# A change to a kernel

A Trainium2 kernel in Tile for eight cores. Each change is traced through the code before it is run; then its result is given, and at the end why.

## The inputs

From the reference program:

~~~python
D_MODEL = 2048
BATCH = 1
SEQ = 512
DEPTH = 1
GRID_W = 64
CTX_LEN = 256
CHUNK = 128
ROWS_PER_CHUNK = CHUNK // GRID_W
MIX_W = D_MODEL
A_WIDTH = MIX_W // 2
A_HEADS = 8
A_HEAD_DIM = A_WIDTH // A_HEADS
B_WIDTH = MIX_W - A_WIDTH
B_HEADS = 4
B_DV = B_WIDTH // B_HEADS
B_DK = B_DV // 2
B_KEY_W = B_HEADS * B_DK
GATE_RANK = 16
GATE_TAU = 16.0
FFN_HIDDEN = -(-8 * D_MODEL // (3 * 256)) * 256
P_IN = 2 * A_WIDTH + 2 * B_KEY_W + 2 * B_WIDTH + 2 * GATE_RANK
EPS = 1e-6
kernel_name = 'hybrid_gmlp_gla_prefix_dit'
_drawn_inputs = setup_float32
def setup_float32(seed: int = 0) -> dict:
    key = jax.random.key(0)
    ks = iter(jax.random.split(key, 32))
    f32 = jnp.float32
    def nrm(shape, scale=1.0):
        return jax.random.normal(next(ks), shape, f32) * scale
    def gain(shape):
        return 1.0 + nrm(shape, 0.05)
    L = DEPTH
    return {
        'x': nrm((BATCH, SEQ, D_MODEL)),
        'c': nrm((BATCH, D_MODEL)),
        'ctx': nrm((BATCH, CTX_LEN, D_MODEL)),
        'c_ctx': nrm((D_MODEL,)),
        'w_mod': nrm((L, D_MODEL, 6 * D_MODEL), 0.5 * D_MODEL ** -0.5),
        'b_mod': nrm((L, 6 * D_MODEL), 0.01),
        'g_pre_mix': gain((L, D_MODEL)),
        'g_post_mix': gain((L, D_MODEL)),
        'g_pre_ffn': gain((L, D_MODEL)),
        'g_post_ffn': gain((L, D_MODEL)),
        'w_in': nrm((L, D_MODEL, P_IN), D_MODEL ** -0.5),
        'gmlp_ln_g': gain((L, A_WIDTH)),
        'gmlp_ln_b': nrm((L, A_WIDTH), 0.01),
        'gmlp_ws': nrm((L, A_HEADS, CHUNK, CHUNK), CHUNK ** -0.5),
        'gmlp_bs': gain((L, A_HEADS, CHUNK)),
        'gla_wd2_fwd': nrm((L, GATE_RANK, B_KEY_W), GATE_RANK ** -0.5),
        'gla_bd_fwd': nrm((L, B_KEY_W), 0.1),
        'gla_wd2_bwd': nrm((L, GATE_RANK, B_KEY_W), GATE_RANK ** -0.5),
        'gla_bd_bwd': nrm((L, B_KEY_W), 0.1),
        'gla_out_g': gain((L, B_WIDTH)),
        'w_out': nrm((L, MIX_W, D_MODEL), MIX_W ** -0.5),
        'w_ffn_in': nrm((L, D_MODEL, 2 * FFN_HIDDEN), D_MODEL ** -0.5),
        'w_ffn_out': nrm((L, FFN_HIDDEN, D_MODEL), FFN_HIDDEN ** -0.5),
    }
def setup_float32(seed=0):
    import zlib
    import numpy as np
    out = dict(_drawn_inputs(seed))
    spreads = {}
    factors = {'ctx': 2.773,
     'c_ctx': 4.233,
     'b_mod': 3.519,
     'g_post_mix': 3.499,
     'g_pre_ffn': 2.853,
     'g_post_ffn': 3.79,
     'gmlp_ln_g': 6.208,
     'gmlp_ln_b': 64.0,
     'gmlp_bs': 6.447,
     'gla_wd2_fwd': 3.473,
     'gla_bd_fwd': 8.0,
     'gla_wd2_bwd': 2.837,
     'gla_bd_bwd': 8.0,
     'gla_out_g': 6.951}
    for name, (base, spread) in spreads.items():
        noise = np.random.default_rng([zlib.crc32(name.encode()), seed]).standard_normal(out[name].shape)
        drawn = base * np.exp(spread * noise) if base else spread * noise
        out[name] = __import__('jax').numpy.asarray(drawn.astype(out[name].dtype))
    for name, factor in factors.items():
        out[name] = (out[name] * factor).astype(out[name].dtype)
    return out
def setup_inputs():
    return {k: jnp.asarray(v).astype(jnp.bfloat16) for k, v in setup_float32(0).items()}
~~~

## The kernel

This version passes the check below. Parts that the changes do not touch are left out, as marked.

~~~python
import contextlib
import numpy as np
import concourse.bass as bass
from concourse import mybir
BF = mybir.dt.bfloat16
F32 = mybir.dt.float32
AF = mybir.ActivationFunctionType
OP = mybir.AluOpType
ORDERED = {mybir.EngineType.Activation, mybir.EngineType.SP, mybir.EngineType.Pool, mybir.EngineType.PE}
RG = [list(range(8))]
D = 2048
KT = 16
EPS = 1e-6
CLAMP = 38.0
HID = 704
DBG = {}
def input_shard_spec():
    return {"w_ffn_out": (None, None, ("core_a", "core_b", "hbm"))}
def _decay_tables():
    t = np.arange(128)
    tabs = np.zeros((128, 2, 640), np.float32)
    for d in range(2):
        def span(lo, hi):
            return ((t >= lo) & (t < hi)).astype(np.float32)
        for i in range(128):
            if d == 0:
                a = span(i + 1, 64) if i < 64 else span(64, i + 1)
                s = (i // 64) * 64
                b = span(i + 1, s + 32) if i < s + 32 else span(s + 32, i + 1)
                iq, ik = span(0, i + 1), span(i + 1, 128)
                m = (i // 32) * 32 + 16
                dd = span(m, i + 1) if i >= m else -span(i + 1, m)
            else:
                a = span(64, i) if i >= 64 else span(i, 64)
                s = (i // 64) * 64
                b = span(s + 32, i) if i >= s + 32 else span(i, s + 32)
                iq, ik = span(i, 128), span(0, i)
                m = (i // 32) * 32 + 16
                dd = span(i, m) if i < m else -span(m, i)
            tabs[:, d, i] = a
            tabs[:, d, 128 + i] = b
# ... lines 42 to 45 left out
def _consts():
    ident = np.eye(128, dtype=np.float32)
    j = np.arange(128)[:, None]
    i = np.arange(128)[None, :]
    maskf = (j <= i).astype(np.float32)
    maskb = (j >= i).astype(np.float32)
# ... lines 52 to 59 left out
C_ID, C_REP, C_TAB = 0, 128, 256
C_TOT = C_TAB + 1280
C_MF = C_TOT + 2
C_W = C_MF + 256
class Mem:
    def __init__(self, pool):
        self.pool, self.n = pool, 0
    def at(self, off, shape, dt, name):
        return self.pool.tile(list(shape), dt, name=name, tag=name, offset=off)
def kernel(tc, ins, outs):
# ... lines 70 to 81 left out
    with tc.sbuf_pool(name="small", bufs=1) as sm, tc.sbuf_pool(name="big", bufs=1) as bigp, \
            tc.psum_pool(name="psum", bufs=8) as pp, contextlib.ExitStack() as order:
        order.enter_context(tc.manual_schedule(engines=ORDERED))
        def ps(shape, dt=F32):
            return pp.tile(list(shape), dt, name="ps", tag="ps")
        def t(shape, dt, name, bufs=None):
            if bufs:
                return sm.tile(list(shape), dt, name=name, tag=name, bufs=bufs)
            return sm.tile(list(shape), dt, name=name, tag=name)
        big = Mem(bigp)
        mm = nc.tensor.matmul
        R1 = 0
        R2 = R1 + 22528
        R3 = R2 + 22528
        R4 = R3 + 24576
        R5 = R4 + 32768
        R6 = R5 + 40960
        R7 = R6 + 16384
        wm2 = big.at(R4, [128, 3, KT, 256], BF, "wm2")
        xT = big.at(R3, [128, KT, 768], BF, "xT")
        win = big.at(R2, [128, KT, 544], BF, "win")
        wug = big.at(R7, [128, KT, 256], BF, "wug")
        wm1 = [[big.at(R5 + 8192 * kh + 4096 * m, [128, 8, 256], BF, "wm1%d%d" % (kh, m)) for m in range(2)] for kh in range(2)]
        PCS = ((0, 4), (4, 8), (8, 12), (12, 14), (14, 16))
        xg = [big.at(R5 + 16384 + 1536 * a, [128, 8, b - a, 96], BF, "xg%d" % q) for q, (a, b) in enumerate(PCS)]
        xown = big.at(R1, [96, D], BF, "xown")
        junk = big.at(R1 + 4096, [96, 1024], BF, "junk")
        junk2 = big.at(R1 + 6144, [96, 1024], BF, "junk2")
        azs = [big.at(R1 + 8192 + 2048 * i, [128, 512], F32, "az%d" % i) for i in range(3)]
        dT = big.at(R1 + 14336, [33, 768], BF, "dT")
        WA = [big.at(R1 + 6144 + 1024 * w, [128, KT, 32], BF, "WA%d" % w) for w in range(2)]
        xsb = [big.at(R1 + 15872 + 192 * a, [128, b - a, 96], BF, "xsb%d" % q) for q, (a, b) in enumerate(PCS)]
        cst = t([128, C_W], BF, "cst")
        rows = t([40, 128], BF, "rows")
        rowb = t([3, 256], BF, "rowb")
        ident = cst[:, C_ID:C_ID + 128]
        tabs = cst[:, C_TAB:C_TAB + 1280].rearrange("p (d m) -> p d m", d=2)
        wmod = ins["w_mod"]
        bmod = ins["b_mod"]
        xd, cd = ins["x"], ins["ctx"]
        wi = ins["w_in"]
        W_D, W_K, W_VV, W_V, W_Q = 0, 32, 160, 288, 416
        def ldw(dst0, n, src, parts=1):
            kn = KT // parts
            for p in range(parts):
                dma(out=win[:, kn * p:kn * p + kn, dst0:dst0 + n], in_=wi[0, 128 * kn * p:128 * kn * (p + 1), src].rearrange("(k p) c -> p k c", p=128))
        def ldm(kh, m):
            dma(out=wm1[kh][m][:], in_=wmod[0, 1024 * kh:1024 * kh + 1024, bass.ds(pid * 256 + 2048 * m, 256)].rearrange("(k p) c -> p k c", p=128))
        adma = nc.scalar.dma_start
        adma(out=win[:, :, W_D:W_D + 32], in_=wi[0, :, 5120:5152].rearrange("(k p) c -> p k c", p=128))
        adma(out=rows[0:16, :], in_=ins["c"][0, :].rearrange("(k p) -> k p", p=128))
        adma(out=rows[16:32, :], in_=ins["c_ctx"][:].rearrange("(k p) -> k p", p=128))
        adma(out=cst[:, 0:256], in_=ctab[:, 0:256])
        dma(out=xown[0:64, :], in_=xd[0, bass.ds(pid * 64, 64), :])
        dma(out=xown[64:96, :], in_=cd[0, bass.ds(pid * 32, 32), :])
        ldm(0, 0)
        ldm(0, 1)
        dma(out=rowb[0:2, :], in_=bmod[0, 0:4096].rearrange("(m c) -> m c", c=2048)[:, bass.ds(pid * 256, 256)])
        dma(out=rowb[2:3, :], in_=ins["g_pre_mix"][:, bass.ds(pid * 256, 256)])
        ldm(1, 0)
        wd2s = t([33, 256], BF, "wd2s")
        nc.vector.memset(wd2s[:], 0.0)
        hcol = bass.ds((pid // 2) * 128, 128)
        dma(out=wd2s[0:16, 0:128], in_=ins["gla_wd2_fwd"][0, :, hcol])
        dma(out=wd2s[16:32, 128:256], in_=ins["gla_wd2_bwd"][0, :, hcol])
        dma(out=wd2s[32:33, 0:128], in_=ins["gla_bd_fwd"][:, hcol])
        dma(out=wd2s[32:33, 128:256], in_=ins["gla_bd_bwd"][:, hcol])
        ldm(1, 1)
        def ldk(q, n):
            dma(out=win[:, 4 * q:4 * q + 4 * n, W_K:W_K + 128], in_=wi[0, 512 * q:512 * q + 512 * n, bass.ds((pid // 2) * 128 + 2560, 128)].rearrange("(k p) c -> p k c", p=128))
        ldk(0, 1)
        ws = t([128, 128], BF, "ws")
        lbrow = t([1, 128], BF, "lbrow")
        bs = t([1, 128], BF, "bs")
        psel = t([32, 4, 128], BF, "psel")
        rowb2 = t([9, 256], BF, "rowb2")
        xres = t([128, 4, 256], BF, "xres")
        wout = t([128, KT, 256], BF, "wout")
        modT = t([128, 8, 8], F32, "modT")
        mpar = t([128, 2, 256], F32, "mpar")
        ssall = t([32, 128], BF, "ssall")
        eps_t = t([128, 1], F32, "eps_t")
        nc.vector.memset(eps_t[:], EPS)
        half_t = t([128, 4], F32, "half_t")
        nc.vector.memset(half_t[:], -0.5)
        ones_t = t([128, 128], BF, "ones_t")
        nc.vector.memset(ones_t[:], 1.0)
        ones = ones_t[:]
        sel4 = t([128, 7], BF, "sel4")
        nc.vector.memset(sel4[:], 0.0)
        nc.vector.memset(sel4[:, 3:4], 1.0)
        def rsqrt(dst, src, n=1):
            nc.gpsimd.tensor_tensor(out=dst, in0=src, in1=half_t[0:src.shape[0], 0:n], op=OP.pow)
        c1 = tc.collective(replica_groups=RG, shared_outs=[modT[:], ssall[:], dT[0:32, :]] + [q[:] for q in xg], sems=8)
        cc = c1.__enter__()
        s_mod, s_ss = cc.sems[0:2]
        s_x = cc.sems[2:7]
        s_d = cc.sems[7]
        nc.vector.memset(dT[32:33, :], 1.0)
        lnexp = lambda: nc.scalar.preload_act_table_set("natural_log_exp_and_others")
        lnexp()
        ss = t([96, 2], F32, "ss")
        nc.scalar.activation(junk[:], xown[:, 0:1024], AF.Square, accum_out=ss[:, 0:1])
        nc.vector.tensor_tensor_reduce(out=junk2[:], in0=xown[:, 1024:2048], in1=xown[:, 1024:2048], scale=1.0, scalar=0.0, op0=OP.mult, op1=OP.add, accum_out=ss[:, 1:2])
        ms = t([96, 1], F32, "ms")
        nc.vector.tensor_tensor(out=ms[:], in0=ss[:, 0:1], in1=ss[:, 1:2], op=OP.add)
        rs = t([96, 1], F32, "rs")
        nc.scalar.activation(rs[:], ms[:], AF.Ln, scale=1.0 / D, bias=eps_t[0:96, :])
        nc.scalar.activation(rs[:], rs[:], AF.Exp, scale=-0.5)
        diag = t([96, 96], BF, "diag")
        nc.vector.tensor_scalar(out=diag[:], in0=ident[0:96, 0:96], scalar1=rs[:], scalar2=None, op0=OP.mult)
        qA = [big.at(R6 + 512 * d, [128, 4, 64], BF, "qA%d" % d) for d in range(2)]
        qB = [big.at(R6 + 1024 + 512 * d, [128, 4, 2, 32], BF, "qB%d" % d) for d in range(2)]
        kA = [big.at(R6 + 2048 + 1024 * d, [128, 4, 128], BF, "kA%d" % d) for d in range(2)]
        kB = [big.at(R6 + 4096 + 2048 * d, [128, 4, 2, 128], BF, "kB%d" % d) for d in range(2)]
        kD = [big.at(R6 + 8192 + 4096 * d, [128, 4, 4, 128], BF, "kD%d" % d) for d in range(2)]
        for d in range(2):
            for z in (kA, kB, kD):
                nc.gpsimd.memset(z[d][:], 0.0)
        pcr = ps([128, 32], BF)
        nc.tensor.transpose(pcr[:], rows[0:32, :], ident[0:32, 0:32])
# ... lines 203 to 205 left out
        pwm = ps([128, 256])
        def warm(n):
            for i in range(n):
                mm(pwm[:], lhsT=ident, rhs=cst[:, 0:256], start=True, stop=True)
# ... lines 210 to 215 left out
        nc.vector.tensor_copy(xsb[0][:], xch[0][:])
        nc.scalar.copy(xsb[1][:], xch[1][:])
        nc.vector.tensor_copy(xsb[2][:], xch[2][:])
        nc.scalar.copy(xsb[3][:], xch[3][:, 0:2, :])
        nc.scalar.copy(xsb[4][:], xch[3][:, 2:4, :])
        def modulate(k):
            R, h = k // 2, k % 2
            q = min(k // 4, 3) + (k >= 14)
            src = xg[q][:, :, k - PCS[q][0], :]
            for (c0, c1_, w, s0, s1) in ((0, 256, 1, 64, 96), (256, 768, 0, 0, 64)):
                dst = xT[:, k, c0:c1_].rearrange("p (r c) -> p r c", r=8)
                sc, sh = modT[:, R, 4 * h + w:4 * h + w + 1], modT[:, R, 4 * h + 2 + w:4 * h + 3 + w]
                if w == 0 or (k > 7 and k not in (8, 12, 14)) or k % 4 == 3:
                    nc.vector.tensor_scalar(out=dst, in0=src[:, :, s0:s1], scalar1=sc, scalar2=sh, op0=OP.mult, op1=OP.add)
                else:
                    nc.scalar.activation(dst, src[:, :, s0:s1], AF.Identity, scale=sc, bias=sh)
        def send_x(q):
            inc = cc.remote_dma_broadcast_einops(xg[q][:].rearrange("p r k c -> p r (k c)"), xsb[q][:].rearrange("p k c -> p (k c)"), remote_sem=s_x[q], repeat="R p f -> S p R f")
            cc.wait_inc(s_x[q], inc, acquire=[xg[q][:]])
        send_x(0)
        prb = ps([128, 2, 4], BF)
        for h in range(2):
            nc.tensor.transpose(prb[:, h, 0:3], rowb[:, 128 * h:128 * h + 128], ident[0:3, 0:3])
        colb = t([128, 2, 3], F32, "colb")
        nc.vector.tensor_copy(colb[:], prb[:, :, 0:3])
        NW = [[[0, 0], [0, 0]], [[0, 0], [5, 0]]]
        pm = [[ps([128, 2]) for h in range(2)] for m in range(2)]
        for kh in range(2):
            for m in (0, 1):
                for h in range(2):
                    warm(NW[kh][m][h])
                    for k in range(8):
                        mm(pm[m][h][:], lhsT=wm1[kh][m][:, k, 128 * h:128 * h + 128], rhs=cs[:, :, 8 * kh + k], start=(kh == 0 and k == 0), stop=(kh == 1 and k == 7))
        msend = t([128, 2, 2, 2], F32, "msend")
        b1 = t([128, 2], F32, "b1")
        nc.vector.tensor_scalar(out=b1[:], in0=colb[:, :, 1], scalar1=1.0, scalar2=None, op0=OP.add)
        for h in range(2):
            nc.vector.tensor_scalar(out=msend[:, h, 1, :], in0=pm[0][h][:], scalar1=colb[:, h, 0:1], scalar2=None, op0=OP.add)
            nc.vector.tensor_scalar(out=msend[:, h, 0, :], in0=pm[1][h][:], scalar1=b1[:, h:h + 1], scalar2=colb[:, h, 2:3], op0=OP.add, op1=OP.mult)
        inc = cc.remote_dma_broadcast_einops(modT[:], msend[:].rearrange("p h s c -> p (h s c)"), remote_sem=s_mod, repeat="R p f -> S p R f")
        cc.wait_inc(s_mod, inc, acquire=[modT[:]])
        send_x(1)
        nc.gpsimd.memset(win[0:1, 4, W_K:W_K + 1], 0.0)
        ldk(1, 1)
        mview = modT[:].rearrange("p R (h s w) -> p (R h) s w", h=2, s=2)
        wdw = win[:, :, W_D:W_D + 32]
        Sbf = t([128, KT, 2], BF, "Sbf")
        nc.vector.tensor_tensor(out=WA[0][:], in0=wdw, in1=mview[:, :, 0, 0].unsqueeze(2).to_broadcast([128, KT, 32]), op=OP.mult)
        nc.gpsimd.tensor_tensor(out=WA[1][:], in0=wdw, in1=mview[:, :, 0, 1].unsqueeze(2).to_broadcast([128, KT, 32]), op=OP.mult)
        nc.vector.tensor_copy(Sbf[:], mview[:, :, 1, :])
        modulate(0)
        pd = ps([32, 98])
        qof = [q for q, (a, b) in enumerate(PCS) for _ in range(a, b)]
        for k in range(KT):
            mm(pd[:, 96:98], lhsT=win[:, k, W_D:W_D + 32], rhs=Sbf[:, k, :], start=(k == 0), stop=(k == KT - 1))
        for (w, lo, hi) in ((0, 0, 64), (1, 64, 96)):
            for k in range(KT):
                mm(pd[:, lo:hi], lhsT=WA[w][:, k, :], rhs=xsb[qof[k]][:, k - PCS[qof[k]][0], lo:hi], start=(k == 0), stop=(k == KT - 1))
        dS = t([32, 2], F32, "dS")
        dsb = t([32, 96], BF, "dsb")
        nc.vector.tensor_copy(dS[:], pd[:, 96:98])
        nc.vector.tensor_scalar(out=dsb[:, 0:64], in0=pd[:, 0:64], scalar1=dS[:, 0:1], scalar2=None, op0=OP.add)
        nc.vector.tensor_scalar(out=dsb[:, 64:96], in0=pd[:, 64:96], scalar1=dS[:, 1:2], scalar2=None, op0=OP.add)
        inc = 0
        for (lo, hi, c0, c1_) in ((0, 64, 256, 768), (64, 96, 0, 256)):
            inc += cc.remote_dma_broadcast_einops(dT[0:32, c0:c1_].rearrange("p (r c) -> p r c", r=8), dsb[:, lo:hi], remote_sem=s_d, repeat="R p f -> S p R f")
        cc.wait_inc(s_d, inc, acquire=[dT[0:32, :]])
        send_x(2)
        nc.gpsimd.memset(win[0:1, 8, W_K:W_K + 1], 0.0)
        ldk(2, 1)
        ldk(3, 1)
        modulate(1)
        modulate(2)
        send_x(3)
        send_x(4)
        nc.gpsimd.memset(cst[0:1, 256:257], 0.0)
        dma(out=cst[:, 256:C_W], in_=ctab[:, 256:C_W])
        ldw(W_Q, 128, bass.ds((pid // 2) * 128 + 2048, 128))
        ldw(W_VV, 128, bass.ds(pid * 128 + 3072, 128))
        dma(out=ws[:], in_=ins["gmlp_ws"][0, bass.ds(pid, 1), :, :].rearrange("o i j -> (o i) j"))
        dma(out=lbrow[:], in_=ins["gmlp_ln_b"][:, bass.ds(pid * 128, 128)])
        dma(out=bs[:], in_=ins["gmlp_bs"][0, bass.ds(pid, 1), :])
        dma(out=psel[:], in_=pstab[bass.ds(pid, 1), :, :, :].rearrange("o a n b -> (o a) n b"))
        ldw(W_V, 128, bass.ds(pid * 128 + 1024, 128))
        dma(out=rowb2[0:4, :], in_=bmod[0, 4096:12288].rearrange("(m c) -> m c", c=2048)[:, bass.ds(pid * 256, 256)])
        for m, nm in enumerate(("g_post_mix", "g_pre_ffn", "g_post_ffn")):
            dma(out=rowb2[4 + m:5 + m, :], in_=ins[nm][:, bass.ds(pid * 256, 256)])
        dma(out=rowb2[7:8, 0:128], in_=ins["gla_out_g"][:, bass.ds(pid * 128, 128)])
        dma(out=rowb2[8:9, 0:128], in_=ins["gmlp_ln_g"][:, bass.ds(pid * 128, 128)])
        dma(out=wug[:, :, 0:128], in_=wi[0, :, bass.ds(pid * 128, 128)].rearrange("(k p) c -> p k c", p=128))
        dma(out=wug[:, :, 128:256], in_=wi[0, :, bass.ds(pid * 128 + 4096, 128)].rearrange("(k p) c -> p k c", p=128))
        dma(out=xres[:], in_=xd[0, :, bass.ds(pid * 256, 256)].rearrange("(t p) c -> p t c", p=128))
        def ldm2(m, k0, k1):
            dma(out=wm2[:, m, k0:k1, :], in_=wmod[0, 128 * k0:128 * k1, bass.ds(pid * 256 + 2048 * (m + 2), 256)].rearrange("(k p) c -> p k c", p=128))
        ldm2(0, 0, KT)
        ldm2(1, 0, KT)
        dma(out=wout[:], in_=ins["w_out"][0, :, bass.ds(pid * 256, 256)].rearrange("(k p) c -> p k c", p=128))
        GOFF = R5
        E1 = [big.at(GOFF + 4096 * d, [128, 4, 4, 128], BF, "E1%d" % d) for d in range(2)]
        EDq = [big.at(GOFF + 8192 + 1024 * d, [128, 4, 128], BF, "EDq%d" % d) for d in range(2)]
        EDk = [big.at(GOFF + 10240 + 1024 * d, [128, 4, 128], BF, "EDk%d" % d) for d in range(2)]
        qD = [big.at(GOFF + 12288 + 1024 * d, [128, 4, 128], BF, "qD%d" % d) for d in range(2)]
        qI = [big.at(GOFF + 14336 + 1024 * d, [128, 4, 128], BF, "qI%d" % d) for d in range(2)]
        kI = [big.at(GOFF + 16384 + 1536 * d, [128, 6, 128], BF, "kI%d" % d) for d in range(2)]
        kIN = [big.at(GOFF + 19456 + 1536 * d, [128, 6, 128], BF, "kIN%d" % d) for d in range(2)]
        scS = [big.at(GOFF + 22528 + 1024 * d, [128, 4, 128], BF, "scS%d" % d) for d in range(2)]
        Sf = [[big.at(GOFF + 28672 + 2048 * d + 512 * n, [128, 128], F32, "Sf%d%d" % (d, n)) for n in range(4)] for d in range(2)]
        Sb = [big.at(GOFF + 25600 + 1024 * d, [128, 4, 128], BF, "Sb%d" % d) for d in range(2)]
        Sc = [big.at(GOFF + 24576 + 512 * d, [128, 128], F32, "Sc%d" % d) for d in range(2)]
        EC = big.at(GOFF + 27648, [128, 2, 2, 128], BF, "EC")
        Dc = [big.at(GOFF + 28672 + 2048 * d, [128, 4, 128], F32, "Dc%d" % d) for d in range(2)]
        la = big.at(GOFF + 32768, [128, 6, 256], BF, "la")
        kT = big.at(GOFF + 35840, [128, 768], BF, "kT")
        vv = big.at(GOFF + 37376, [128, 6, 128], BF, "vv")
        qT = big.at(GOFF + 38912, [128, 512], BF, "qT")
        def proj(w0, c0, c1_):
            p = ps([128, c1_ - c0])
            for k in range(KT):
                mm(p[:], lhsT=win[:, k, w0:w0 + 128], rhs=xT[:, k, c0:c1_], start=(k == 0), stop=(k == KT - 1))
            return p
        for k in range(3, 8):
            modulate(k)
        warm(4)
        pkx_, pkc_ = ps([128, 512]), ps([128, 256])
        def kproj(ka, kb):
            for (pd, c0, c1_) in ((pkc_, 0, 256), (pkx_, 256, 768)):
                for k in range(ka, kb):
                    mm(pd[:], lhsT=win[:, k, W_K:W_K + 128], rhs=xT[:, k, c0:c1_], start=(k == 0), stop=(k == KT - 1))
        pls = [ps([128, 512]) for pr in range(3)]
        zm = big.at(R1 + 4096, [128, 512], F32, "zm")
        def la_pl(pr):
            for c in range(2):
                n = 2 * pr + c
                mm(pls[pr][:, 256 * c:256 * c + 256], lhsT=dT[:, 128 * n:128 * n + 128], rhs=wd2s[:], start=True, stop=True)
        def la_abs(pr):
            nc.scalar.activation(azs[pr][:], pls[pr][:], AF.Abs)
        def la_exp(pr):
            nc.scalar.activation(azs[pr][:], azs[pr][:], AF.Exp, scale=-1.0)
        def la_ln(pr):
            nc.scalar.activation(azs[pr][:], azs[pr][:], AF.Ln, bias=1.0)
            nc.vector.scalar_tensor_tensor(out=la[:, 2 * pr:2 * pr + 2, :].rearrange("p n c -> p (n c)"), in0=pls[pr][:], scalar=0.0, in1=azs[pr][:], op0=OP.min, op1=OP.subtract)
        kproj(0, 4)
        kproj(4, 8)
        for pr in (1, 2, 0):
            la_pl(pr)
        la_abs(1)
        la_abs(2)
        modulate(8)
        la_abs(0)
        la_exp(1)
        for k in range(9, 12):
            modulate(k)
        la_exp(2)
        la_ln(1)
        kproj(8, 12)
        modulate(12)
        modulate(13)
        la_ln(2)
        la_exp(0)
        kproj(12, 14)
        modulate(14)
        modulate(15)
        la_ln(0)
        kproj(14, 16)
        nc.scalar.copy(kT[:, 0:256], pkc_[:])
        nc.vector.tensor_copy(kT[:, 256:768], pkx_[:])
        pk = proj(W_Q, 256, 768)
        nc.vector.tensor_scalar(out=qT[:], in0=pk[:], scalar1=128.0 ** -0.5, scalar2=None, op0=OP.mult)
        pv = ps([128, 2, 128])
        for n in range(2):
            for k in range(KT):
                mm(pv[:, n, :], lhsT=xT[:, k, 128 * n:128 * n + 128], rhs=win[:, k, W_VV:W_VV + 128], start=(k == 0), stop=(k == KT - 1))
        nc.vector.tensor_copy(vv[:, 0:2, :], pv[:])
        tot = t([128, 2, 6], F32, "tot")
        kTv = kT[:].rearrange("p (n i) -> p n i", n=6)
        kx = kTv[:, 2:6, :]
        qx = qT[:].rearrange("p (n i) -> p n i", n=4)
        vg = t([128, 4, 128], F32, "vg")
        def mul(o, a, b):
            nc.vector.tensor_tensor(out=o, in0=a, in1=b, op=OP.mult)
        def e1(d, n):
            pe = ps([128, 512])
            mm(pe[:], lhsT=la[:, 2 + n, 128 * d:128 * d + 128], rhs=tabs[:, d, 0:512], start=True, stop=True)
            nc.scalar.activation(E1[d][:, n, :, :].rearrange("p g i -> p (g i)"), pe[:], AF.Exp)
        def ed(d):
            pdd = ps([128, 4, 128])
            for n in range(4):
                mm(pdd[:, n, :], lhsT=la[:, 2 + n, 128 * d:128 * d + 128], rhs=tabs[:, d, 512:640], start=True, stop=True)
            nc.vector.tensor_scalar(out=Dc[d][:], in0=pdd[:], scalar1=CLAMP, scalar2=-CLAMP, op0=OP.min, op1=OP.max)
            nc.scalar.activation(EDq[d][:], Dc[d][:], AF.Exp)
            nc.scalar.activation(EDk[d][:], Dc[d][:], AF.Exp, scale=-1.0)
        def vtile(n):
            pv = ps([128, 256])
            c0 = 256 + 128 * n
            for k in range(KT):
                mm(pv[:], lhsT=xT[:, k, c0:c0 + 128], rhs=win[:, k, W_VV:W_VV + 256], start=(k == 0), stop=(k == KT - 1))
            nc.vector.tensor_copy(vv[:, 2 + n, :], pv[:, 0:128])
            return lambda: nc.scalar.activation(vg[:, n, :], pv[:, 128:256], AF.Gelu_apprx_tanh)
        def muls(d):
            ql, kl = (64, 0) if d == 0 else (0, 64)
            mul(kI[d][:, 2:6, :], kx, E1[d][:, :, 3, :])
            mul(qI[d][:], qx, E1[d][:, :, 2, :])
            mul(qA[d][:], qx[:, :, ql:ql + 64], E1[d][:, :, 0, ql:ql + 64])
            mul(kA[d][:, :, kl:kl + 64], kx[:, :, kl:kl + 64], E1[d][:, :, 0, kl:kl + 64])
            for b in range(2):
                q0 = 64 * b + (32 if d == 0 else 0)
                k0 = 64 * b + (0 if d == 0 else 32)
                mul(qB[d][:, :, b, :], qx[:, :, q0:q0 + 32], E1[d][:, :, 1, q0:q0 + 32])
                mul(kB[d][:, :, b, k0:k0 + 32], kx[:, :, k0:k0 + 32], E1[d][:, :, 1, k0:k0 + 32])
            mul(qD[d][:], qx, EDq[d][:])
            for b in range(4):
                mul(kD[d][:, :, b, 32 * b:32 * b + 32], kx[:, :, 32 * b:32 * b + 32], EDk[d][:, :, 32 * b:32 * b + 32])
        pt_ = ps([128, 2, 6])
        for d in range(2):
            for n in range(6):
                mm(pt_[:, d, n:n + 1], lhsT=la[:, n, 128 * d:128 * d + 128], rhs=cst[:, C_TOT:C_TOT + 1], start=True, stop=True)
        nc.scalar.activation(tot[:], pt_[:], AF.Exp)
        pc = ps([128, 2, 2, 128])
        for d in range(2):
            for n in range(2):
                mm(pc[:, d, n, :], lhsT=la[:, n, 128 * d:128 * d + 128], rhs=tabs[:, d, 384:512], start=True, stop=True)
        nc.scalar.activation(EC[:], pc[:], AF.Exp)
        for d in range(2):
            mul(kI[d][:, 0:2, :], kTv[:, 0:2, :], EC[:, d, :, :])
        for n in range(4):
            e1(0, n)
        order.close()
        order.enter_context(tc.manual_schedule(engines=ORDERED | {mybir.EngineType.DVE}))
        ed(0)
        for n in range(4):
            e1(1, n)
        ed(1)
        muls(0)
        vact0 = vtile(0)
        muls(1)
        vact1 = vtile(1)
        prb2 = ps([128, 2, 16], BF)
        nc.tensor.transpose(prb2[:, 0, 0:9], rowb2[:, 0:128], ident[0:9, 0:9])
        nc.tensor.transpose(prb2[:, 1, 0:7], rowb2[0:7, 128:256], ident[0:7, 0:7])
        colb2 = t([128, 9, 2], F32, "colb2")
        nc.vector.tensor_copy(colb2[:, 0:7, :].rearrange("p m h -> p h m"), prb2[:, :, 0:7])
        nc.vector.tensor_copy(colb2[:, 7:9, 0], prb2[:, 0, 7:9])
        def trans(d):
            ptr = ps([128, 8, 128], BF)
            need = [0, 1] + ([2, 3, 4] if d == 0 else [3, 4, 5])
            for n in need:
                nc.tensor.transpose(ptr[:, n, :], kI[d][:, n, :], ident)
            lo, hi = need[2], need[4] + 1
            nc.scalar.copy(kIN[d][:, 0:2, :], ptr[:, 0:2, :])
            nc.scalar.copy(kIN[d][:, lo:hi, :], ptr[:, lo:hi, :])
        corder = [[0, 1], [1, 0]]
        xorder = [[0, 1, 2, 3], [3, 2, 1, 0]]
        pkx = []
        def kv(d, n):
            mm(pkx[d][:, n, :], lhsT=kIN[d][:, 2 + n, :], rhs=vv[:, 2 + n, :], start=True, stop=True)
        def ctx_state(d):
            pkc = ps([128, 2, 128])
            for n in range(2):
                mm(pkc[:, n, :], lhsT=kIN[d][:, n, :], rhs=vv[:, n, :], start=True, stop=True)
            pkx.append(ps([128, 4, 128]))
            for n in (0, 1, 2) if d == 0 else (2, 1):
                kv(d, n)
            nc.scalar.copy(Sc[d][:], pkc[:, corder[d][0], :])
            nc.vector.scalar_tensor_tensor(out=Sf[d][xorder[d][0]][:], in0=Sc[d][:], scalar=tot[:, d, corder[d][1]:corder[d][1] + 1], in1=pkc[:, corder[d][1], :], op0=OP.mult, op1=OP.add)
        def state_bf(d, n):
            if d == 0:
                nc.gpsimd.tensor_copy(Sb[d][:, n, :], Sf[d][n][:])
            else:
                nc.scalar.copy(Sb[d][:, n, :], Sf[d][n][:])
        def states(d):
            for ii in range(3):
                n, m = xorder[d][ii:ii + 2]
                nc.vector.scalar_tensor_tensor(out=Sf[d][m][:], in0=Sf[d][n][:], scalar=tot[:, d, 2 + n:3 + n], in1=pkx[d][:, n, :], op0=OP.mult, op1=OP.add)
                state_bf(d, m)
        def scores(d):
            psc = ps([128, 4, 128])
            for n in range(4):
                for b in range(4):
                    mm(psc[:, n, 32 * b:32 * b + 32], lhsT=kD[d][:, n, b, :], rhs=qD[d][:, n, 32 * b:32 * b + 32], start=(n == 0 and b == 0), stop=False)
                for b in range(2):
                    q0 = 64 * b + (32 if d == 0 else 0)
                    mm(psc[:, n, q0:q0 + 32], lhsT=kB[d][:, n, b, :], rhs=qB[d][:, n, b, :], start=False, stop=False)
                ql = 64 if d == 0 else 0
                mm(psc[:, n, ql:ql + 64], lhsT=kA[d][:, n, :], rhs=qA[d][:, n, :], start=False, stop=(n == 3))
            msk = cst[:, C_MF + 128 * d:C_MF + 128 * d + 128].unsqueeze(1).to_broadcast([128, 4, 128])
            nc.vector.tensor_tensor(out=scS[d][:], in0=psc[:], in1=msk, op=OP.mult)
        uT = t([128, 4, 128], BF, "uT")
        gh = t([128, 4, 128], BF, "gh")
        G = t([128, 4, 128], F32, "G")
        pug = {}
        def ug(n, j, k0=0, k1=KT, fill=None):
            if k0 == 0:
                pug[n, j] = ps([128, 128])
            c0 = 256 + 128 * n
            for k in range(k0, k1):
                mm(pug[n, j][:], lhsT=wug[:, k, 128 * j:128 * j + 128], rhs=xT[:, k, c0:c0 + 128], start=(k == 0), stop=(k == KT - 1))
                if fill:
                    next(fill)
        def uact(n):
            nc.scalar.activation(uT[:, n, :], pug[n, 0][:], AF.Gelu_apprx_tanh)
        def gact(n):
            nc.scalar.activation(gh[:, n, :], pug[n, 1][:], AF.Tanh, scale=0.5)
            nc.vector.scalar_tensor_tensor(out=G[:, n, :], in0=gh[:, n, :], scalar=1.0, in1=pug[n, 1][:], op0=OP.add, op1=OP.mult)
        def steps(g, n=100):
            for _ in range(n):
                if next(g, "end") == "end":
                    return
        st = t([128, 4, 6], F32, "st")
        def bn(n):
            nc.vector.bn_stats(st[:, n, :], vg[:, n, :])
        wf = ins["w_ffn_in"]
        wfih = [big.at(r, [128, 8, 2 * HID], BF, "wfi%d" % i) for i, r in enumerate((R1, R2))]
        def ldwfi(h, q, part):
            ks = 1024 * h + 512 * q
            for (o, n, so) in (((0, 352, 0),), ((768, 352, 8 * HID),),
                               ((352, 352, 352),), ((1120, 288, 8 * HID + 352), (704, 64, 8 * HID + 640)))[part]:
                dma(out=wfih[h][:, 4 * q:4 * q + 4, o:o + n], in_=wf[0, ks:ks + 512, bass.ds(pid * HID + so, n)].rearrange("(k p) c -> p k c", p=128))
        def gated_ldwfi(*pieces):
            h, q, part = pieces[0]
            o = (0, 768, 352, 1120)[part]
            nc.gpsimd.memset(wfih[h][0:1, 4 * q:4 * q + 4, o:o + 1], 0.0)
            for p in pieces:
                ldwfi(*p)
# ... lines 539 to 562 left out
        vact2()
        nc.scalar.copy(wsum[:], pws[:])
        state_bf(1, 3)
        states(0)
# ... lines 567 to 570 left out
        bsb = t([128, 128], F32, "bsb")
        nc.scalar.copy(bsb[:], pb[:])
        for tt in range(4):
            nc.scalar.activation(t([128, 256], BF, "nj", bufs=2)[:], xres[:, tt, :], AF.Square, scale=D ** -0.5, accum_out=sums[:, tt, 3:4])
# ... lines 575 to 578 left out
        outgh = t([128, 1], F32, "outgh")
        nc.vector.tensor_scalar(out=outgh[:], in0=colb2[:, 7, 0:1], scalar1=0.5, scalar2=None, op0=OP.mult)
        def vstat(lo, hi):
            for n in range(lo, hi):
                nc.vector.bn_aggr(mv[:, n, :], st[:, n, :])
            nc.vector.tensor_scalar(out=vr[:, lo:hi], in0=mv[:, lo:hi, 1], scalar1=EPS, scalar2=None, op0=OP.add)
            rsqrt(vr2[:, lo:hi], vr[:, lo:hi], hi - lo)
        def vnorm(lo, hi):
            for n in range(lo, hi):
                nc.vector.tensor_scalar(out=vn[:, n, :], in0=vg[:, n, :], scalar1=mv[:, n, 0:1], scalar2=vr2[:, n:n + 1], op0=OP.subtract, op1=OP.mult)
# ... lines 589 to 598 left out
        def mod2(pm_, wt):
            for h in range(2):
                for k in range(KT):
                    mm(pm_[:, h:h + 1], lhsT=wt[:, k, 128 * h:128 * h + 128], rhs=cs[:, 0, k:k + 1], start=(k == 0), stop=(k == KT - 1))
                    if k % 2:
                        yield
        pos = [ps([128, 2, 128]) for i in range(2)]
        sq = big.at(GOFF, [128, 512], BF, "sq")
        pss = ps([4, 128])
        for m in (1, 0):
            for n in (2 * m + 1, 2 * m):
                pon = pos[m][:, n % 2, :]
                for d in range(2):
                    mm(pon, lhsT=vv[:, 2 + n, :], rhs=scS[d][:, n, :], start=(d == 0), stop=False)
                for d in range(2):
                    mm(pon, lhsT=Sb[d][:, n, :], rhs=qI[d][:, n, :], start=False, stop=(d == 1))
# ... lines 615 to 617 left out
        for n in (3, 2, 1, 0):
            mm(pss[:], lhsT=sel4[:, 3 - n:7 - n], rhs=sq[:, 128 * n:128 * n + 128], start=(n == 3), stop=(n == 0))
        ssm = big.at(GOFF + 6144, [4, 128], BF, "ssm")
        nc.vector.tensor_copy(ssm[:], pss[:])
        inc = cc.remote_dma_broadcast_einops(ssall[:], ssm[:], remote_sem=s_ss, repeat="R p f -> S (R p) f")
# ... lines 623 to 631 left out
        def split(col):
            nc.vector.tensor_copy(hl[:, 0, :], col)
            nc.vector.tensor_tensor(out=hl[:, 1, :], in0=col, in1=hl[:, 0, :], op=OP.subtract)
        def row_bcast(dst):
            pb_ = ps([128, 2, 128])
            for h in range(2):
                for i in range(2):
                    mm(pb_[:, h, :], lhsT=hl[:, i, h:h + 1].to_broadcast([128, 128]), rhs=ident, start=(i == 0), stop=(i == 1))
            nc.scalar.copy(dst, pb_[:].rearrange("p h c -> p (h c)"))
        oR = big.at(GOFF + 1024, [128, 4, 128], F32, "oR")
        rb = big.at(GOFF + 3072, [128, 512], F32, "rb")
        psr = [ps([128, 128]), ps([128, 384])]
        pa = [ps([128, 128]), ps([128, 384])]
        def part(p, lo, hi):
            return p[0][:] if lo == 0 else p[1][:, 128 * lo - 128:128 * hi - 128]
        for lo, hi in ((0, 1), (1, 4)):
            for n in range(lo, hi):
# ... lines 649 to 653 left out
        def mix(lo, hi):
            nc.vector.scalar_tensor_tensor(out=a1[:, lo:hi, :], in0=part(pa, lo, hi).rearrange("p (n i) -> p n i", i=128), scalar=colb2[:, 8, 0:1], in1=bsb[:].unsqueeze(1).to_broadcast([128, hi - lo, 128]), op0=OP.mult, op1=OP.add)
        def gate(n):
            nc.vector.tensor_tensor(out=ab[:, n, 0, :], in0=a1[:, n, :], in1=uT[:, n, :], op=OP.mult)
            nc.vector.tensor_tensor(out=ab[:, n, 1, :], in0=oR[:, n, :], in1=G[:, n, :], op=OP.mult)
# ... lines 659 to 696 left out
        def send_y(tt, cc, sem):
            inc = cc.remote_dma_broadcast_einops(yall[tt][:].rearrange("p r s c -> p r (s c)"), ab[:, tt, :, :].rearrange("p s c -> p (s c)"), remote_sem=sem, repeat="R p f -> S p R f")
            cc.wait_inc(sem, inc, acquire=[yall[tt][:]])
        def y_chain(tt, cc, sem_s, sem_h):
# ... lines 701 to 717 left out
            sr = t([128, 4], F32, "sr", bufs=2)
            nc.vector.tensor_reduce(out=sr[:], in_=sg[:, tt, :, :].rearrange("p r f -> p f r"), axis=mybir.AxisListType.X, op=OP.add)
            q = t([128, 2], F32, "q", bufs=2)
            r1, r2 = t([128, 1], F32, "r1", bufs=2), t([128, 1], F32, "r2", bufs=2)
# ... lines 722 to 728 left out
            hb = hbs[tt % 2]
            nc.vector.tensor_scalar(out=hb[:], in0=x1[:, tt, :], scalar1=r2[:], scalar2=None, op0=OP.mult)
            yield
            hs = hss[tt % 2]
# ... lines 733 to 745 left out
            def hmul(pq, off):
                for k in range(KT):
                    mm(pq, lhsT=wfih[k // 8][:, k % 8, off:off + 128], rhs=hall[tt][:, k // 2, k % 2, :], start=(k == 0), stop=(k == KT - 1))
# ... lines 749 to 763 left out
        def send_hid(tt, cc, sem):
            inc = cc.remote_dma_broadcast_einops(hida[tt][:, 0:40, :].rearrange("p (r i) c -> p r (i c)", r=8), hown[tt][:, 0:5, :].rearrange("p i c -> p (i c)"), remote_sem=sem, repeat="R p f -> S p R f")
            for j in range(4):
                inc += cc.remote_dma_broadcast_einops(hida[tt][:, 40 + j, :], hown[tt][64 + 16 * j:80 + 16 * j, 5, :], remote_sem=sem, repeat="R p f -> S (R p) f")
            cc.wait_inc(sem, inc, acquire=[hida[tt][:]])
        c1.__exit__(None, None, None)
        with tc.collective(replica_groups=RG, shared_outs=[sg[:, :, 0:8, :]] + [r[:] for r in yall] + [h[:] for h in hall], sems=12) as cc:
            s_y, s_s, s_h = cc.sems[0:4], cc.sems[4:8], cc.sems[8:12]
            C = [y_chain(tt, cc, s_s[tt], s_h[tt]) for tt in range(4)]
            F = [ffn_in_tile(tt) for tt in range(4)]
            A, A2, B, Q1, Q2, H, T = (lambda tt: next(C[tt]),) * 7
            def AA(tt):
                A(tt)
                A2(tt)
            def Q(tt):
                Q1(tt)
                Q2(tt)
# ... lines 781 to 833 left out
            wm3 = big.at(R7, [128, KT, 256], BF, "wm3")
            nc.gpsimd.memset(wm3[0:1, 0, 0:1], 0.0)
            dma(out=wm3[:], in_=wmod[0, :, bass.ds(pid * 256 + 2048 * 5, 256)].rearrange("(k p) c -> p k c", p=128))
            nc.gpsimd.memset(wfo[0:1, :, 0:1], 0.0)
            wfv = ins["w_ffn_out"][0].rearrange("(r h) c -> r h c", r=8)
            for r in range(8):
# ... lines 840 to 855 left out
        def f_chain(tt, cc, sem_s, sem_o):
# ... lines 857 to 867 left out
            r3 = t([128, 1], F32, "r3", bufs=2)
            nc.vector.tensor_reduce(out=r3[:], in_=sg3[:, tt, :], axis=mybir.AxisListType.X, op=OP.add)
            nc.scalar.activation(r3[:], r3[:], AF.Ln, scale=1.0 / D, bias=eps_t[:])
            nc.scalar.activation(r3[:], r3[:], AF.Exp, scale=-0.5)
# ... lines 872 to 881 left out
        with tc.collective(replica_groups=RG, shared_outs=[sg3[:]] + [h[:] for h in hida] + [o[:] for o in ofin], sems=13) as cc:
# ... lines 883 to 889 left out
            O = [f_chain(tt, cc, s_3[tt], s_o[tt:tt + 1] if tt < 3 else s_o[3:5]) for tt in range(4)]
# ... lines 891 to 895 left out
~~~

## The check

Each version is built for the chip and then run in the instruction-level simulator with its race detector on. The run must end, and the outputs must be finite and agree with the reference within bounds. A version can fail by a data race, a semaphore race, a deadlock, NaN or inf, wrong values, a read of memory that it has not written, or a refusal by the build. The simulator fills memory that was never written with NaN and refuses most reads of bytes that still belong to an earlier tile. Tile gives a tile its slot at its first write; tiles of one tag take their slots in the order in which the code first writes them, while other ready work may be reordered; a deadlock over slots is found when the kernel is built.

## Change 1, to the kernel above

~~~diff
--- before.py
+++ after.py
@@ -139,6 +139,7 @@
         dma(out=rowb[0:2, :], in_=bmod[0, 0:4096].rearrange("(m c) -> m c", c=2048)[:, bass.ds(pid * 256, 256)])
         dma(out=rowb[2:3, :], in_=ins["g_pre_mix"][:, bass.ds(pid * 256, 256)])
         ldm(1, 0)
+        ldm(1, 1)
         wd2s = t([33, 256], BF, "wd2s")
         nc.vector.memset(wd2s[:], 0.0)
         hcol = bass.ds((pid // 2) * 128, 128)
@@ -146,7 +147,6 @@
         dma(out=wd2s[16:32, 128:256], in_=ins["gla_wd2_bwd"][0, :, hcol])
         dma(out=wd2s[32:33, 0:128], in_=ins["gla_bd_fwd"][:, hcol])
         dma(out=wd2s[32:33, 128:256], in_=ins["gla_bd_bwd"][:, hcol])
-        ldm(1, 1)
         def ldk(q, n):
             dma(out=win[:, 4 * q:4 * q + 4 * n, W_K:W_K + 128], in_=wi[0, 512 * q:512 * q + 512 * n, bass.ds((pid // 2) * 128 + 2560, 128)].rearrange("(k p) c -> p k c", p=128))
         ldk(0, 1)
@@ -257,13 +257,18 @@
         send_x(1)
         nc.gpsimd.memset(win[0:1, 4, W_K:W_K + 1], 0.0)
         ldk(1, 1)
+        ldk(2, 1)
+        order.close()
+        order.enter_context(tc.manual_schedule(engines=ORDERED | {mybir.EngineType.DVE}))
         mview = modT[:].rearrange("p R (h s w) -> p (R h) s w", h=2, s=2)
         wdw = win[:, :, W_D:W_D + 32]
         Sbf = t([128, KT, 2], BF, "Sbf")
         nc.vector.tensor_tensor(out=WA[0][:], in0=wdw, in1=mview[:, :, 0, 0].unsqueeze(2).to_broadcast([128, KT, 32]), op=OP.mult)
         nc.gpsimd.tensor_tensor(out=WA[1][:], in0=wdw, in1=mview[:, :, 0, 1].unsqueeze(2).to_broadcast([128, KT, 32]), op=OP.mult)
         nc.vector.tensor_copy(Sbf[:], mview[:, :, 1, :])
-        modulate(0)
+        for k in range(4):
+            modulate(k)
+        warm(14)
         pd = ps([32, 98])
         qof = [q for q, (a, b) in enumerate(PCS) for _ in range(a, b)]
         for k in range(KT):
@@ -281,11 +286,8 @@
             inc += cc.remote_dma_broadcast_einops(dT[0:32, c0:c1_].rearrange("p (r c) -> p r c", r=8), dsb[:, lo:hi], remote_sem=s_d, repeat="R p f -> S p R f")
         cc.wait_inc(s_d, inc, acquire=[dT[0:32, :]])
         send_x(2)
-        nc.gpsimd.memset(win[0:1, 8, W_K:W_K + 1], 0.0)
-        ldk(2, 1)
+        nc.gpsimd.memset(win[0:1, 12, W_K:W_K + 1], 0.0)
         ldk(3, 1)
-        modulate(1)
-        modulate(2)
         send_x(3)
         send_x(4)
         nc.gpsimd.memset(cst[0:1, 256:257], 0.0)
@@ -333,9 +335,8 @@
             for k in range(KT):
                 mm(p[:], lhsT=win[:, k, w0:w0 + 128], rhs=xT[:, k, c0:c1_], start=(k == 0), stop=(k == KT - 1))
             return p
-        for k in range(3, 8):
+        for k in range(4, 8):
             modulate(k)
-        warm(4)
         pkx_, pkc_ = ps([128, 512]), ps([128, 256])
         def kproj(ka, kb):
             for (pd, c0, c1_) in ((pkc_, 0, 256), (pkx_, 256, 768)):
@@ -377,15 +378,6 @@
         modulate(15)
         la_ln(0)
         kproj(14, 16)
-        nc.scalar.copy(kT[:, 0:256], pkc_[:])
-        nc.vector.tensor_copy(kT[:, 256:768], pkx_[:])
-        pk = proj(W_Q, 256, 768)
-        nc.vector.tensor_scalar(out=qT[:], in0=pk[:], scalar1=128.0 ** -0.5, scalar2=None, op0=OP.mult)
-        pv = ps([128, 2, 128])
-        for n in range(2):
-            for k in range(KT):
-                mm(pv[:, n, :], lhsT=xT[:, k, 128 * n:128 * n + 128], rhs=win[:, k, W_VV:W_VV + 128], start=(k == 0), stop=(k == KT - 1))
-        nc.vector.tensor_copy(vv[:, 0:2, :], pv[:])
         tot = t([128, 2, 6], F32, "tot")
         kTv = kT[:].rearrange("p (n i) -> p n i", n=6)
         kx = kTv[:, 2:6, :]
@@ -411,17 +403,21 @@
                 mm(pv[:], lhsT=xT[:, k, c0:c0 + 128], rhs=win[:, k, W_VV:W_VV + 256], start=(k == 0), stop=(k == KT - 1))
             nc.vector.tensor_copy(vv[:, 2 + n, :], pv[:, 0:128])
             return lambda: nc.scalar.activation(vg[:, n, :], pv[:, 128:256], AF.Gelu_apprx_tanh)
-        def muls(d):
-            ql, kl = (64, 0) if d == 0 else (0, 64)
+        def mulk(d):
+            kl = 0 if d == 0 else 64
             mul(kI[d][:, 2:6, :], kx, E1[d][:, :, 3, :])
+            mul(kA[d][:, :, kl:kl + 64], kx[:, :, kl:kl + 64], E1[d][:, :, 0, kl:kl + 64])
+            for b in range(2):
+                k0 = 64 * b + (0 if d == 0 else 32)
+                mul(kB[d][:, :, b, k0:k0 + 32], kx[:, :, k0:k0 + 32], E1[d][:, :, 1, k0:k0 + 32])
+        def mulq(d):
+            ql = 64 if d == 0 else 0
             mul(qI[d][:], qx, E1[d][:, :, 2, :])
             mul(qA[d][:], qx[:, :, ql:ql + 64], E1[d][:, :, 0, ql:ql + 64])
-            mul(kA[d][:, :, kl:kl + 64], kx[:, :, kl:kl + 64], E1[d][:, :, 0, kl:kl + 64])
             for b in range(2):
                 q0 = 64 * b + (32 if d == 0 else 0)
-                k0 = 64 * b + (0 if d == 0 else 32)
                 mul(qB[d][:, :, b, :], qx[:, :, q0:q0 + 32], E1[d][:, :, 1, q0:q0 + 32])
-                mul(kB[d][:, :, b, k0:k0 + 32], kx[:, :, k0:k0 + 32], E1[d][:, :, 1, k0:k0 + 32])
+        def muld(d):
             mul(qD[d][:], qx, EDq[d][:])
             for b in range(4):
                 mul(kD[d][:, :, b, 32 * b:32 * b + 32], kx[:, :, 32 * b:32 * b + 32], EDk[d][:, :, 32 * b:32 * b + 32])
@@ -435,19 +431,30 @@
             for n in range(2):
                 mm(pc[:, d, n, :], lhsT=la[:, n, 128 * d:128 * d + 128], rhs=tabs[:, d, 384:512], start=True, stop=True)
         nc.scalar.activation(EC[:], pc[:], AF.Exp)
+        nc.scalar.copy(kT[:, 0:256], pkc_[:])
+        nc.vector.tensor_copy(kT[:, 256:768], pkx_[:])
         for d in range(2):
             mul(kI[d][:, 0:2, :], kTv[:, 0:2, :], EC[:, d, :, :])
         for n in range(4):
             e1(0, n)
-        order.close()
-        order.enter_context(tc.manual_schedule(engines=ORDERED | {mybir.EngineType.DVE}))
+        mulk(0)
+        pk = proj(W_Q, 256, 768)
+        nc.vector.tensor_scalar(out=qT[:], in0=pk[:], scalar1=128.0 ** -0.5, scalar2=None, op0=OP.mult)
         ed(0)
         for n in range(4):
             e1(1, n)
+        mulq(0)
         ed(1)
-        muls(0)
+        muld(0)
+        pv = ps([128, 2, 128])
+        for n in range(2):
+            for k in range(KT):
+                mm(pv[:, n, :], lhsT=xT[:, k, 128 * n:128 * n + 128], rhs=win[:, k, W_VV:W_VV + 128], start=(k == 0), stop=(k == KT - 1))
+        nc.vector.tensor_copy(vv[:, 0:2, :], pv[:])
+        mulk(1)
+        mulq(1)
+        muld(1)
         vact0 = vtile(0)
-        muls(1)
         vact1 = vtile(1)
         prb2 = ps([128, 2, 16], BF)
         nc.tensor.transpose(prb2[:, 0, 0:9], rowb2[:, 0:128], ident[0:9, 0:9])
~~~

### Trace

1. The diff, hunk by hunk.
 - Hunks 1 and 2: `ldm(1, 1)` moves ahead of the `wd2s` memset and its loads. It touches `wm1[1][1]`.
 - Hunk 3: `ldk(2, 1)` moves up behind `ldk(1, 1)` (win k 8..11, columns 32..159). The schedule context is closed and reopened with DVE ordered. `modulate(0..3)` come before `pd`, and `warm(14)` is added on `pwm`.
 - Hunk 4: the gate memset moves from `win[0:1, 8, ...]` to `win[0:1, 12, ...]`, and `modulate(1)` and `modulate(2)` leave.
 - Hunk 5: the modulate loop is `range(4, 8)`, and `warm(4)` goes.
 - Hunk 6: the `kT` copies, the `W_Q` projection with `qT`, and the context `pv` with `vv[:, 0:2]` leave their old places.
 - Hunk 7: `muls` splits into `mulk`, `mulq` and `muld`.
 - Hunk 8: the removed pieces return in a new order around `e1` and `ed`. The old `order.close()` pair is dropped.

2. `ldm(1, 1)`: it fills `wm1[1][1]` at R5+12288..16384. The first reader is the `pm` loop at kh=1, m=1, far below. The `wd2s` loads are first read in `la_pl`. The bytes are disjoint from `wd2s`, so only queue order changes.

3. `ldk` and the gates. `ldk(q, 1)` writes `win[:, 4q:4q+4, 32:160]`.
 - q=2 writes k 8..11, and no gate memset touches those bytes any more. Does something else have to write or protect them? The first reader is `kproj(8, 12)`, later in code.
 - The new memset hits k=12, column 32. `ldk(3, 1)` covers k 12..15, columns 32..159, so the zero is overwritten by a DMA that comes after it in code.
 - Could the memset clash with the `pd` matmuls, which read `win[:, k, W_D:W_D + 32]`? Those columns are 0..31, disjoint from column 32. Each k is loaded exactly once: 0, 1, 2, 3.

4. The context switch. `order.close()` followed by `order.enter_context(...)` is the same pair that stood later, moved up, and both points lie between `c1.__enter__()` and `c1.__exit__`. PE, ACT, Pool and SP remain in code order, and DVE joins them. The question becomes whether DVE in code order can wait on something that waits on DVE.

5. DVE, first stretch: `WA[0]`, `Sbf`, `modulate(0..3)`, `dS`, two `dsb`.
 - `modulate(0..3)` use q = min(k//4, 3) + (k >= 14) = 0, so only `xg[0]` is needed. Its send and `wait_inc(s_x[0], ...)` are in `send_x(0)`, before `pm`.
 - Across cores: can a core's `dsb` now wait for a peer that waits for this `dsb`? The peer's `send_x(0)` needs its own `xsb[0]`, copied earlier, and nothing of any `dsb`, so there is no circle.
 - `modT` was acquired at `s_mod` above. For k=0,1,2 the w=1 part goes to ACT; for k=3 both parts go to DVE. Neither needs `pd`.
 - `pd` needs `WA`, `Sbf`, `xsb` and `win`, and its writer PE has only `warm(14)` in front.

6. `warm(14)`: each matmul reads `cst[:, 0:256]` and writes `pwm[:]` (256 fp32, half a bank) with start=True, and no printed line reads `pwm`. The later DMA writes `cst[:, 256:C_W]`, other bytes. The printed last use of `pwm` is now earlier, so its slot is held for less time.

7. DVE, second stretch: modulate 4..7 (`xg[1]`), 8..11 (`xg[2]`), the subtract of `la_ln(1)`, modulate 12 and 13, `la_ln(2)`, modulate 14 and 15, `la_ln(0)`.
 - ACT in order: modulate 4..6, abs 1, abs 2, modulate(8), abs 0, exp 1, exp 2, ln 1, modulate(12), ln 2, exp 0, modulate(14), ln 0. ACT's inputs are `pls` from PE and `xg`; none comes from a later DVE instruction.
 - PE: `kproj(8, 12)` waits for DVE's modulate 9..11, which precede the first subtract. The order is consistent.
 - Overlays: `la` for pr=1 occupies R5+33792..34816, inside `xg[2]` (28672..34816), whose last reader `modulate(11)` comes first. For pr=2 it is 34816..35840 in `xg[3]`, read by modulate 12 and 13, also first. For pr=0 it lies in `xg[2]` again.

8. Moved `kT`, `qT`, `vv`: these lie at R5+35840..39936, over `xg[3]` and `xg[4]` (to 40960). Their writes were already after `modulate(15)` and are now later still.
 - `kTv`, `kx` and `qx` are only views, made before the bytes exist. Who reads first? `mul(kI[d][:, 0:2, :], kTv[:, 0:2, :], ...)` stands after `nc.scalar.copy(kT[:, 0:256], pkc_[:])`.
 - `mulk(0)` reads `kx` after `tensor_copy(kT[:, 256:768], ...)`. `mulq(0)` reads `qx` after the `qT` scaling. `vv[:, 0:2]` is first read in `ctx_state`, further down.
 - Every read has its writer above it.

9. PSUM slots (8), in order of first write, from the `kproj` phase: `pkc_`, `pkx_`, pls 1, pls 2, pls 0. That is five.
 - `pt_` reads all six `la` rows, so all three `pls` are consumed by the time it is written. `pc` follows, giving four live. Then four `pe` give at most eight.
 - `pk` is the next tile. It needs a free slot, from `pt_`, `pc`, `pkc_` or `pkx_`. ACT runs tot, EC, the `kT` copy and the four exps; DVE's `kT` copy follows the last subtract. None waits for `pk`.
 - DVE `mulk(0)` waits for ACT's `e1(0, 3)`, whose `pe` PE issues before `pk`. Even one slot fewer leaves the same releases available.

10. The next round. PE: `pk`, `pdd`, four `pe`, `pdd`, `pv`, two vtiles. DVE: `qT`, `Dc[0]`, `mulq(0)`, `Dc[1]`, `muld(0)`, `vv` copy, `mulk(1)`, `mulq(1)`, `muld(1)`, two `vv` copies. ACT: `EDq[0]`, `EDk[0]`, four exps into `E1[1]`, `EDq[1]`, `EDk[1]`.
 - Is there a loop? ACT's `EDq[0]` waits for `Dc[0]`, which waits for PE's first `pdd`. `mulq(0)` needs `E1[0]` and `qT`, both done. `muld(0)` needs `EDq[0]` and `EDk[0]`, issued on ACT before `EDq[1]`. `mulk(1)` needs `E1[1]`. All edges point backward in code.
 - At most the two vtile tiles stay held for their deferred Gelu. Each other tile is drained by an instruction already listed.

11. Split of `muls`: `kI`, `kA`, `kB` in `mulk`; `qI`, `qA`, `qB` in `mulq`; `qD`, `kD` in `muld`.
 - For d=0, kl=0 and ql=64; for d=1, kl=64 and ql=0. Both match the old pairs. `k0` and `q0` keep their formulas.
 - All three run for both d: eight products of the old body and six call lines in total, none lost or doubled. The Pool zero fill of `kA`, `kB`, `kD` stays far above.
 - `Sf` overlays `Dc` (28672..32768) but is first written in `ctx_state`, after both `ed`.

12. Legality. No operand changes shape or memory. Moved DVE products read SBUF twice from partition 0. The `qT` scaling and the `kT` and `vv` copies take one PSUM input into SBUF, which the Trainium skill's PSUM page allows VectorE and ScalarE. The context `pv` group shares one bank across two column ranges with sequential start flags; n=0 finishes before n=1 starts, so clearing the bits harms no open group.

13. Weighing. No fault was found. The riskiest change is DVE in strict order from `WA[0]` on, with `pt_`, `pc` and four `pe` allocated before `pkc_` and `pkx_` drain. It is closed by the ACT and DVE `kT` copies, which stand ahead of anything that waits on `pk`. What remains is the left-out lines (`pcr` region, `xch`), whose slots are not visible. The forecast is a pass.

Verdict before the run: it passes the check (chance of passing: 85 in 100).

### Result

The version deadlocked.

~~~text
concourse.bass_interp.DeadlockException: Deadlock detected!
Tile la_477 (needed by I-531, InstTensorScalarPtr from kernel.py::357) is waiting for a slot of tag 'la' (without tag= or offset=, a tile's tag is its name) of pool 'big' (bufs=1); live tiles on the bytes of that tag's free slots: xg3_118.
Tile wfi0_751 (needed by I-754, InstDMACopy from kernel.py::539) is waiting for a slot of tag 'wfi0' (without tag= or offset=, a tile's tag is its name) of pool 'big' (bufs=1); live tiles on the bytes of that tag's free slots: az0_123, az1_124, az2_125.
If tiles on the same bytes must be live at the same time, give one of them other bytes, for example with offset= or a larger ring window.
Core 0, ins I-541, InstTensorScalarPtr from kernel.py::229 deadlocked waiting for instruction I-531, InstTensorScalarPtr from kernel.py::357 to start in instruction I-541
Core 0, ins I-542, InstTensorScalarPtr from kernel.py::229 deadlocked waiting for instruction I-541, InstTensorScalarPtr from kernel.py::229 to start in instruction I-542
Core 0, ins I-543, InstTensorScalarPtr from kernel.py::229 deadlocked waiting for instruction I-542, InstTensorScalarPtr from kernel.py::229 to start in instruction I-543
Core 0, ins I-545, InstTensorScalarPtr from kernel.py::357 deadlocked waiting for instruction I-543, InstTensorScalarPtr from kernel.py::229 to start in instruction I-545
Core 0, ins I-548, InstMatmult from kernel.py::344 deadlocked waiting for instruction I-542, InstTensorScalarPtr from kernel.py::229 to complete in instruction I-548
Core 0, ins I-549, InstMatmult from kernel.py::344 deadlocked waiting for instruction I-541, InstTensorScalarPtr from kernel.py::229 to complete in instruction I-549
Core 0, ins I-549, InstMatmult from kernel.py::344 deadlocked waiting for instruction I-548, InstMatmult from kernel.py::344 to start in instruction I-549
[cut]
~~~

## Trying a fix

`la` is one tile at R5+32768..35840, and its slot is taken whole at its first write, the subtract of `la_ln(1)` (I-531, line 357). Those bytes overlap `xg[3]` at 34816..37888, whose last readers are `modulate(12)` and `modulate(13)`. The DVE parts of these are I-541, I-542 and I-543 (line 229), behind I-531 in code. The moved `order.close()` pair, which orders DVE already here, makes I-541 wait for I-531, while I-531 waits for `xg3_118`. I-545 (`la_ln(2)`) and the matmuls I-548 and I-549 (line 344) follow; `wfi0_751`, blocked by the `az` tiles, is likely a consequence. The message is cut after I-549. While `la` is one tile on these bytes, its first write must follow `modulate(13)`. Moving the call `la_ln(1)` there supplies this and keeps DVE ordered; the other two `la_ln` calls already stand behind it.

~~~diff
--- before.py
+++ after.py
@@ -368,8 +368,8 @@
             modulate(k)
         la_exp(2)
-        la_ln(1)
         kproj(8, 12)
         modulate(12)
         modulate(13)
+        la_ln(1)
         la_ln(2)
         la_exp(0)
~~~

All readers of `xg[2]` and `xg[3]` now precede the first write of `la`, and `modulate(12)` and `modulate(13)` need only received data and `modT`. ACT still runs Ln 1 after Exp 1. The three `pls` tiles stay held slightly longer, but with `pkc_`, `pkx_` and possibly `pwm` they make six of eight PSUM slots, and `pt_` waits for `la` anyway. `kT`, `vv`, `qT`, `kI` and `Dc` follow their overlays' readers. A left-out line could still hide a second ordering fault. Chance of passing: 86 in 100.

The patched version passed the check.

The run confirms that the moved `la_ln(1)` call removes the deadlock and that no second fault was hidden; it was no run on a chip. It cures the fault and keeps the DVE ordered, but also puts ACT's Ln 1 behind its part of `modulate(12)`, which the fault did not require. Of the three `pls` tiles only `pls[1]` has its last reader moved later in the code. Three `la` tiles, one per pair, would let the call stay; untested. The run also bears out that the `wfi0` block was a consequence: the patch leaves `wfi0` and the `az` tiles as they were, and the `az` tiles are last read by the `la_ln` subtracts, which the deadlock held up.

## Why change 1 failed

Tile gives a tile its slot at its first write, and the slot spans the whole tile, even where that write fills only rows 2 and 3 of `la`. The rule stands in the check text, and the run bears it out. Before the change the same calls stood in the same order, but DVE was not in `ORDERED` there, so those modulates could run before the subtract.

On a chip. The build stops while the instructions are being ordered, so no program exists and nothing reaches a chip.

The trace in hindsight. Step 7 is wrong. It found the overlay, then split it by row pair: "For pr=2 it is 34816..35840 in `xg[3]`, read by modulate 12 and 13, also first." That treats each write as claiming only its own bytes, while `la` is one tile. The slot rule, the offsets and the call order were all printed.

Step 4 asked the right question, whether ordered DVE can wait on something that waits on DVE. Step 7 answered it by data flow and by the bytes of each single write. Step 13 inherits the error: it rightly names DVE in strict order as the riskiest change, but looks for the danger in the PSUM slots.

Steps 8, 9 and 11 hold: `kT`, `vv` and `qT` are first written after `modulate(15)`, the PSUM slots suffice, and the eight products are all kept. The patched version leaves these as they were.

To carry over. When an engine is newly put into code order, check for each tile it writes first every tile that was written earlier in the code on any byte of that tile, not just on the bytes of this write. Its last use on that engine must stand earlier in the code, and no use of it on another engine may wait for this write or for a later instruction of that engine.
